# A change to a kernel

A Trainium2 kernel in raw Bass. Each change is traced through the code before it is run; then its result is given, and at the end why.

## The inputs

From the reference program:

~~~python
D_MODEL = 1024
BATCH = 1
SEQ = 512
DEPTH = 2
DEC_BATCH = 1
DEC_SEQ = 64
PAST_LEN = 512
CHUNK = 64
N_A_LAYERS = DEPTH // 2
N_B_LAYERS = DEPTH - N_A_LAYERS
MLSTM_HEADS = 8
MLSTM_QK_DIM = D_MODEL // (2 * MLSTM_HEADS)
MLSTM_V_DIM = D_MODEL // MLSTM_HEADS
MLSTM_IN_WIDTH = 2 * MLSTM_HEADS * MLSTM_QK_DIM + MLSTM_HEADS * MLSTM_V_DIM + D_MODEL + 2 * MLSTM_HEADS
GATE_SOFTCAP = 15.0
SB_HEADS = 8
SB_HEAD_DIM = D_MODEL // SB_HEADS
SB_QUERY_BLOCK = 128
D_FF = 2816
CONV_WIDTH = 3
NORM_EPS = 1e-6
NEG_BIG = -1e30
kernel_name = "yoco_mlstm_stickbreaking_convffn_step"
_drawn_inputs = setup_inputs
def setup_inputs(seed: int = 0) -> dict:
    key = jax.random.key(seed)
    ks = jax.random.split(key, 24)
    f32 = jnp.float32
    D = D_MODEL
    def nrm(k, shape, scale):
        return jax.random.normal(k, shape, f32) * scale
    b_gates = jnp.concatenate([nrm(ks[10], (N_A_LAYERS, MLSTM_HEADS), 0.1),
                               3.0 + nrm(ks[11], (N_A_LAYERS, MLSTM_HEADS), 0.1)], axis=-1)
    return {
        'x_prompt': nrm(ks[0], (BATCH, SEQ, D), 1.0),
        'x_sample': nrm(ks[1], (DEC_BATCH, DEC_SEQ, D), 1.0),
        'cache_k': nrm(ks[2], (DEC_BATCH, PAST_LEN, SB_HEADS, SB_HEAD_DIM), 1.0),
        'cache_v': nrm(ks[3], (DEC_BATCH, PAST_LEN, SB_HEADS, SB_HEAD_DIM), 1.0),
        'state_mlstm_c': nrm(ks[4], (N_A_LAYERS, DEC_BATCH, MLSTM_HEADS, MLSTM_QK_DIM, MLSTM_V_DIM), 0.1),
        'state_mlstm_n': nrm(ks[5], (N_A_LAYERS, DEC_BATCH, MLSTM_HEADS, MLSTM_QK_DIM), 0.1),
        'state_mlstm_m': nrm(ks[6], (N_A_LAYERS, DEC_BATCH, MLSTM_HEADS), 0.5),
        'state_ffn_conv': nrm(ks[7], (DEPTH, DEC_BATCH, CONV_WIDTH - 1, D_FF), 1.0),
        'g_mix_norm': 1.0 + nrm(ks[8], (DEPTH, D), 0.02),
        'w_mlstm_in': nrm(ks[9], (N_A_LAYERS, D, MLSTM_IN_WIDTH), D ** -0.5),
        'b_mlstm_gates': b_gates,
        'g_mlstm_out': 1.0 + nrm(ks[12], (N_A_LAYERS, D), 0.02),
        'w_mlstm_out': nrm(ks[13], (N_A_LAYERS, D, D), D ** -0.5),
        'g_kv_norm': 1.0 + nrm(ks[14], (D,), 0.02),
        'w_kv': nrm(ks[15], (D, 2 * D), D ** -0.5),
        'w_sb_q': nrm(ks[16], (N_B_LAYERS, D, D), D ** -0.5),
        'w_sb_o': nrm(ks[17], (N_B_LAYERS, D, D), D ** -0.5),
        'g_ffn_norm': 1.0 + nrm(ks[18], (DEPTH, D), 0.02),
        'w_ffn_up': nrm(ks[19], (DEPTH, D, 2 * D_FF), D ** -0.5),
        'w_ffn_conv': nrm(ks[20], (DEPTH, CONV_WIDTH, D_FF), CONV_WIDTH ** -0.5),
        'b_ffn_conv': nrm(ks[21], (DEPTH, D_FF), 0.02),
        'w_ffn_down': nrm(ks[22], (DEPTH, D_FF, D), D_FF ** -0.5),
        'g_final': 1.0 + nrm(ks[23], (D,), 0.02),
    }
def setup_inputs(seed=0):
    import zlib
    import numpy as np
    out = dict(_drawn_inputs(seed))
    spreads = {}
    factors = {'state_mlstm_n': 64.0,
     'state_mlstm_m': 3.321,
     'g_mlstm_out': 4.769,
     'g_kv_norm': 8.239,
     'b_ffn_conv': 4.036,
     'g_final': 24.25,
     'cache_k': 10.779,
     'g_ffn_norm': 2.749}
    for name, (base, spread) in spreads.items():
        noise = np.random.default_rng([zlib.crc32(name.encode()), seed]).standard_normal(out[name].shape)
        drawn = base * np.exp(spread * noise) if base else spread * noise
        out[name] = __import__('jax').numpy.asarray(drawn.astype(out[name].dtype))
    for name, factor in factors.items():
        out[name] = (out[name] * factor).astype(out[name].dtype)
    return out
~~~

## The kernel

This version passes the check below. Parts that the changes do not touch are left out, as marked.

~~~python
import concourse.bass as bass
from concourse import mybir
from contextlib import ExitStack
P = 128
D = 1024
TP, TS = 512, 64
T = TP + TS
HALF = T // 2
BANK = 512
KT = D // P
H = 8
DK, DV = D // (2 * H), D // H
DH = D // H
PAST = 512
# ... lines 15 to 17 left out
EPS = 1e-6
CAP = 15.0
NEG_BIG = -1e30
PAIRS = H // 2
IN_BLOCKS, IN_USES = 6, 16
G_LI, G_LF, G_ROWS = 0, 32, 40
C_MIX, C_OUT, C_KV, C_FFN, C_FIN, C_N0 = 0, 16, 24, 32, 48, 56
C_CONV, CONV_ROWS = 60, 88
C_PREV = C_CONV + 2 * CONV_ROWS
C_ALL = C_PREV + 2 * 44
LN_EXP = "natural_log_exp_and_others"
# ... lines 29 to 32 left out
PAR_USE, CONV_USE, GATES_USE = 2, KT + 1, KT + 2
class Pos:
    def __init__(self, const, i=None, stride=0):
        self.const, self.i, self.stride = const, i, stride
    def at(self, k=0, times=1):
        n = (self.const + k) * times
        return n if self.i is None else self.i * (self.stride * times) + n
    def plus(self, k):
        return Pos(self.const + k, self.i, self.stride)
    @property
    def slot(self):
        return self.const % 2
    def turn(self, k=0, times=1):
        n = (self.const // 2 + k) * times
        return n if self.i is None else self.i * (self.stride // 2 * times) + n
class Chain:
    def __init__(self, eng, sem):
        self.eng, self.sem, self.n, self.i, self.k = eng, sem, 0, None, 0
    def link(self, ins):
        ins.then_inc(self.sem, 1)
        self.n += 1
        self.eng.wait_ge(self.sem, self.n if self.i is None else self.i * self.k + self.n)
    def enter(self, i, k):
        self.i, self.k, self.start = i, k, self.n
    def leave(self, turns):
        assert self.n - self.start == self.k, (self.n - self.start, self.k)
        self.i, self.n = None, self.start + self.k * turns
def plan():
    b, u = 0, GATES_USE + 1
    at = {"in": (b, u)}
# ... lines 63 to 78 left out
AT = plan()
LAST_BLOCK = AT["end"][0]
def trunk_kernel(nc, A, O):
    ctx = ExitStack()
    with ctx:
        def sb(name, shape, dt=F32, scope=ctx):
            return scope.enter_context(nc.sbuf_tensor(name, shape, dt))
        def sem(name):
            return ctx.enter_context(nc.semaphore(name))
        def fb(x):
            return x.bitcast(F32)
        x = sb("x", [P, KT, T])
        xh, xl = sb("xh", [P, KT, T], F32R), sb("xl", [P, KT, T], F32R)
        hh, hl = sb("hh", [P, KT, T], F32R), sb("hl", [P, KT, T], F32R)
        wraw = sb("wraw", [P, 2, KT, P])
        whi, wlo = sb("whi", [P, 2, KT, P], F32R), sb("wlo", [P, 2, KT, P], F32R)
        ident, ones = sb("ident", [P, P]), sb("ones", [P, P])
        mean_d, mean_v = sb("mean_d", [P, P]), sb("mean_v", [P, P])
        neg_tri = sb("neg_tri", [P, P])
        neg_tri_r, neg_one_r = sb("neg_tri_r", [P, P], F32R), sb("neg_one_r", [P, P], F32R)
        eps = sb("eps", [P, 1])
        par = sb("par", [P, C_ALL])
        out_half = sb("out_half", [P, KT])
        rstd, rstd_q = sb("rstd", [P, T]), sb("rstd_q", [P, T])
        ssq, sq = sb("ssq", [P, T]), sb("sq", [P, 2, T])
# ... lines 104 to 111 left out
        graw = sb("graw", [P, KT, G_ROWS], scope=setup)
        ghi, glo = sb("ghi", [P, KT, G_ROWS], F32R, setup), sb("glo", [P, KT, G_ROWS], F32R, setup)
        setup.close()
        ml = ExitStack()
# ... lines 116 to 122 left out
        dec, sdec = sb("dec", [P, 4, BANK], scope=ml), sb("sdec", [P, 4, BANK], scope=ml)
        num, nsq = sb("num", [P, 2, T], scope=ml), sb("nsq", [P, T], scope=ml)
        dn, inv = sb("dn", [P, T], scope=ml), sb("inv", [P, T], scope=ml)
        hm = sb("hm", [P, T], scope=ml)
        gwint, gbias = sb("gwint", [H, TS], scope=ml), sb("gbias", [G_ROWS, 1], scope=ml)
# ... lines 128 to 134 stand in the diff
        gb, eb = sb("gb", [P, 2, T], scope=ml), sb("eb", [P, 2, T], scope=ml)
        wint = sb("wint", [P, TS], scope=ml)
        c0s, n0b = sb("c0s", [P, DV], scope=ml), sb("n0b", [P, P], scope=ml)
# ... lines 138 to 147 left out
        sp, prob = sb("sp", [P, 4, BANK], scope=att), sb("prob", [P, 4, BANK], scope=att)
# ... lines 149 to 153 left out
        kfa, qfa, vfa = sb("kfa", [P, 5 * P], scope=att), sb("qfa", [P, T], scope=att), sb("vfa", [P, T], scope=att)
        ktok, vta = sb("ktok", [P, 5, P], scope=att), sb("vta", [P, 2, 5, P], scope=att)
        ck, cv = sb("ck", [P, 4, P], scope=att), sb("cv", [P, 2, 4, P], scope=att)
        ckT = sb("ckT", [P, PAST], scope=att)
        att.close()
        yT = sb("yT", [P, KT, T], scope=late)
        ytok = sb("ytok", [P, 5, D], scope=late)
        factor = sb("factor", [P, 2, 5], scope=late)
        late.close()
        slots = [ctx.enter_context(nc.psum_tensor(f"slot{s}", [P, 2 * BANK], F32)) for s in range(2)]
        Z = ctx.enter_context(nc.psum_tensor("Z", [P, 4 * BANK], F32))
        Zb = Z[:, :].rearrange("p (b n) -> p b n", b=4)
# ... lines 166 to 170 left out
        out_full = sem("out_full")
        out_free = [sem("out_free0"), sem("out_free1")]
        chain_dve, chain_act, chain_pool = sem("chain_dve"), sem("chain_act"), sem("chain_pool")
        passed = sem("passed")
        consts_ready, pads_ready = sem("consts_ready"), sem("pads_ready")
        prow_loaded, conv_loaded = sem("prow_loaded"), sem("conv_loaded")
        x_loaded, g_loaded = sem("x_loaded"), sem("g_loaded")
        gbias_loaded, x2_loaded = sem("gbias_loaded"), sem("x2_loaded")
        g_high, g_split = sem("g_high"), sem("g_split")
        x_high, x_split = sem("x_high"), sem("x_split")
        x_square, x_summed = sem("x_square"), sem("x_summed")
# ... lines 182 to 184 left out
        rows_stored, pair_loaded = sem("rows_stored"), sem("pair_loaded")
# ... lines 186 to 191 stand in the diff
        prev_ready, conv_ready = sem("prev_ready"), sem("conv_ready")
# ... lines 193 to 195 left out
        z_full, z_abs, z_log, z_kept = sem("z_full"), sem("z_abs"), sem("z_log"), sem("z_kept")
        sp_raw, sp_masked, sp_high, sp_split = sem("sp_raw"), sem("sp_masked"), sem("sp_high"), sem("sp_split")
        last_full, last_split = sem("last_full"), sem("last_split")
        negs_ready = sem("negs_ready")
# ... lines 200 to 206 stand in the diff
            return w.rearrange("(k p) n -> p k n", p=P)
        w_in, w_out = by_rows(A["w_mlstm_in"][0]), by_rows(A["w_mlstm_out"][0])
# ... lines 209 to 211 left out
        K_COL, V_COL = H * DK, 2 * H * DK
        O_COL = V_COL + H * DV
        G_COL = O_COL + D
        def ds(start, size=1):
            return slice(start, start + size) if isinstance(start, int) else bass.ds(start, size)
        def fb(ap):
            return ap.bitcast(F32)
        def tile_of(buf, m):
            return buf[:, ds(m), :].rearrange("p a n -> p (a n)")
        def slot(u):
            return slots[u.slot]
# ... lines 223 to 228 left out
        def full(eng, u):
            eng.wait_ge(out_full, u.at(1))
        def copied(eng, u):
            eng.wait_ge(out_free[u.slot], u.turn(2))
# ... lines 233 to 241 left out
        def scaled(phase, which, s, per=1, k=0):
            return Pos(AT[phase][which] + s.const * per + k, s.i, s.stride * per)
        def B(phase, s, per=1, k=0):
            return scaled(phase, 0, s, per, k)
        def U(phase, s, per=1, k=0):
            return scaled(phase, 1, s, per, k)
        def in_pos(i):
            return Pos(AT["in"][0], i, IN_BLOCKS), Pos(AT["in"][1], i, IN_USES)
# ... lines 250 to 256 stand in the diff
        def att_steps(eng, body):
# ... lines 258 to 265 left out
        def _(dma):
            def load_block(b, src, nk=KT):
                dma.wait_ge(w_split, b.at(1))
                apart(dma)
                dma.dma_start(wraw[:, b.slot, 0:nk, :], src).then_inc(w_loaded[b.slot], 16)
# ... lines 271 to 277 left out
            with dma.Fori(0, PAIRS) as i:
                b, _ = in_pos(i)
                load_block(b.plus(0), w_in[:, :, ds(i * P + K_COL, P)])
# ... lines 281 to 286 stand in the diff
                    dma.dma_start(gb[:, e, :], rows_d[ds(i * 2 + e), :].broadcast_to([P, T])).then_inc(pair_loaded, 16)
                    dma.dma_start(eb[:, e, :], rows_d[ds(i * 2 + (e + H)), :].broadcast_to([P, T])).then_inc(pair_loaded, 16)
                    dma.dma_start(wint[e * DK:(e + 1) * DK, :],
# ... lines 290 to 296 stand in the diff
            def load_ffn(layer):
                done = 0
                for t, n in enumerate(THIRDS):
                    up, down = ("up", layer, t), ("down", layer, t)
# ... lines 301 to 309 left out
            def load_head(s, c):
# ... lines 311 to 313 left out
                head = ds(s.at(0, P), P)
                cache = [A[name][0].rearrange("(t p) h d -> p t (h d)", p=P) for name in ("cache_k", "cache_v")]
# ... lines 316 to 322 stand in the diff
                load_block(B("kvq", s, 3, 2), w_q[:, :, head])
            att_steps(dma, load_head)
# ... lines 325 to 331 stand in the diff
                    dma.dma_start(O["y_s"][0, :, :], ytok[0:TS, t, :]).then_inc(y_stored, 16)
            dma.wait_ge(y_stored, 5 * 16)
        @block.tensor
        def _(pe):
            mm = nc.tensor.matmul
            def take(u):
                pe.wait_ge(out_free[u.slot], u.turn(1))
            def product(b, u, rh, rl, tiles=None, nk=KT, lh=whi, ll=wlo, rows=P, ks=None):
                ks = range(nk) if ks is None else ks
                if ks[0] == 0:
                    take(u)
                    if b is not None:
                        pe.wait_ge(w_split, b.at(3))
                for k in ks:
                    if tiles is not None:
                        tiles(k)
                    hi = lh[:, b.slot, k, :] if b is not None else lh[:, k, :]
                    lo = ll[:, b.slot, k, :] if b is not None else ll[:, k, :]
                    for half in range(2):
                        out = slot(u)[0:rows, half * BANK:half * BANK + HALF]
                        cols = slice(half * HALF, (half + 1) * HALF)
                        mm(out, hi, rh[:, k, cols], start=(k == 0), stop=False)
                        mm(out, hi, rl[:, k, cols], start=False, stop=False)
                        last = mm(out, lo, rh[:, k, cols], start=False, stop=(k == nk - 1))
                return last
            def weights_product(b, u, rh, rl, tiles=None, nk=KT):
                product(b, u, rh, rl, tiles, nk).then_inc(out_full, 1)
# ... lines 359 to 397 left out
            def by_tokens(to, src, n=5):
                take(to)
                for t in range(n):
                    w = P if t < 4 else TS
                    last = nc.tensor.transpose(slot(to)[0:w, t * P:(t + 1) * P], src[:, t * P:t * P + w], ident[:, :])
                last.then_inc(out_full, 1)
            with pe.Fori(0, PAIRS) as i:
# ... lines 405 to 410 stand in the diff
                for g, src in enumerate((ga, gwin)):
                    for t in range(5):
                        n = P if t < 4 else TS
# ... lines 414 to 424 stand in the diff
                    rows = slice(e * DK, (e + 1) * DK)
                    pe.wait_ge(sdec_ready, i * 2 + (e + 1))
# ... lines 427 to 435 left out
                    if e == 1:
# ... lines 437 to 440 left out
                        mm(slot(to)[:, TP:T], mean_v[:, :], nsq[:, TP:T], start=True, stop=True).then_inc(out_full, 1)
                    pe.wait_ge(sdec_ready, i * 2 + (e + 2))
# ... lines 443 to 459 stand in the diff
                for j in range(4):
                    mm(slot(to)[:, 0:2 * DV + 1], kw[:, j, :], vtok[:, j, :], start=(j == 0), stop=(j == 3))
                mm(slot(to)[:, BANK:BANK + 2 * DV + 1], kw[0:TS, 4, :], vtok[0:TS, 4, :], start=True,
                   stop=True).then_inc(out_full, 1)
                to = u.plus(U_SSQ[1])
                take(to)
# ... lines 466 to 479 stand in the diff
                        weights_product(B(phase, s), U(phase, s), hh, hl)
            def h_tiles(base):
                return lambda k: pe.wait_ge(h_split, 1 + base + k + 1)
            def ffn_products(layer, n, hbase):
                done = 0
                for t, nt in enumerate(THIRDS):
                    up, down = ("up", layer, t), ("down", layer, t)
# ... lines 487 to 501 left out
            def scores(s):
                if s.const:
                    pe.wait_ge(log_ready, s.at(0))
                else:
                    pe.wait_ge(rstd_ready, 1)
                copied(pe, att_use(s, S_K))
                copied(pe, att_use(s, S_Q))
                for j in range(4):
                    mm(Zb[:, j, 0:TP - P * j], kfa[:, j * P:(j + 1) * P], qfa[:, j * P:TP],
                       start=True, stop=(j < 3))
                copied(pe, att_use(s, S_CKT))
                for j in range(4):
                    mm(Zb[:, 3, P + j * TS:P + (j + 1) * TS], ckT[:, j * P:(j + 1) * P], qfa[:, TP:T],
                       start=False, stop=False)
                mm(Zb[:, 3, P + 4 * TS:P + 5 * TS], kfa[:, TP:TP + P], qfa[:, TP:T], start=False,
                   stop=True).then_inc(z_full, 1)
            def keep_sums(c):
                pe.wait_ge(z_kept, c.at(1))
                pe.wait_ge(sp_split, c.at(1))
                for j in range(4):
                    for n, part in enumerate((sph, spl)):
                        for jp in range(j, 4):
                            mm(Zb[:, j, (jp - j) * P:TP - P * j], (neg_tri_r if jp == j else neg_one_r)[:, :],
                               part[:, jp, 0:TP - P * jp], start=(n == 0 and jp == j), stop=(j < 3 and n == 1 and jp == 3))
                target = Zb[:, 3, P:P + 5 * TS].rearrange("p (j n) -> p j n", j=5)
                for n, part in enumerate((sph, spl)):
                    late_keys = part[:, 3, P:P + 5 * TS].rearrange("p (j n) -> p j n", j=5)
                    mm(target, neg_tri_r[:, :], late_keys, start=False, stop=False)
                    for jp in range(1, 5):
                        last = mm(target[:, 0:jp, :], neg_one_r[:, :],
                                  late_keys[:, jp:jp + 1, :].broadcast_to([P, jp, TS]), start=False,
                                  stop=(n == 1 and jp == 4))
                last.then_inc(log_full, 1)
            def values(c, out, done):
                e = c.const % 2
                pe.wait_ge(prob_ready, c.at(1))
                pe.wait_ge(cv_loaded[e], c.turn(1, 16))
                for j in range(4):
                    mm(out[:, j * P:TP], vta[:, e, j, :], prob[:, j, 0:TP - P * j], start=(j == 0), stop=(j == 3))
                for j in range(4):
                    mm(out[:, TP:T], cv[:, e, j, :], prob[:, 3, P + j * TS:P + (j + 1) * TS],
                       start=(j == 0), stop=False)
                mm(out[:, TP:T], vta[:, e, 4, :], prob[:, 3, P + 4 * TS:P + 5 * TS], start=False,
                   stop=True).then_inc(done, 1)
            def att_step(s, c):
                if s is None:
# ... lines 548 to 564 stand in the diff
                    take(att_use(s, S_AV))
# ... lines 566 to 568 left out
            last_head = Pos(H - 1)
            def heads(k):
                if k == H - 2:
                    copied(pe, att_use(last_head, S_AV))
# ... lines 573 to 579 stand in the diff
            pe.wait_ge(rows_taken, 2 * FT + 1)
            for l in range(2):
                nc.tensor.transpose(slot(u)[0:88, l * P:(l + 1) * P],
# ... lines 583 to 602 stand in the diff
            chain = Chain(dve, chain_dve)
# ... lines 604 to 621 left out
            def replace(b, gain=None):
                split(b.plus(2), gain)
            def norm_split(ev, m, gain):
                dve.wait_ge(x_high, ev.at(1))
                lo, xm, hi = tile_of(xl, m), tile_of(x, m), fb(tile_of(xh, m))
                if gain is None:
                    ins = v.tensor_tensor(lo, xm, hi, ALU.subtract)
                else:
                    ins = v.scalar_tensor_tensor(out=lo, in0=xm, scalar=gain, in1=hi,
# ... lines 631 to 641 left out
            def factored(u, out, factor=rstd):
                full(dve, u)
                v.tensor_tensor(two(out), halves(u), two(factor[:, :]), ALU.mult).then_inc(out_free[u.slot], 1)
            v.memset(Z[:, :], 0.0)
            for m in range(KT + 1):
                if m == PAR_USE:
                    full(dve, Pos(PAR_USE))
# ... lines 649 to 654 stand in the diff
                    v.tensor_copy(x[:, m, :], slot(u)[:, 0:T]).then_inc(out_free[u.slot], 1)
# ... lines 656 to 669 stand in the diff
            v.tensor_copy(par[:, C_CONV:C_ALL], slot(u)[:, 0:C_ALL - C_CONV]).then_inc(out_free[u.slot], 1)
# ... lines 671 to 703 left out
            pair_in(*in_pos(0), 1)
# ... lines 705 to 718 stand in the diff
                dve.wait_ge(cols_ready, i + 1)
                for rows, t0, t1 in ((P, 0, 4), (TS, 4, 5)):
                    last = v.tensor_tensor(
# ... lines 722 to 745 left out
                for e in range(2):
                    dve.wait_ge(s_full, i * 2 + (e + 1))
                    dve.wait_ge(dec_ready, i * 2 + (e + 1))
                    for j in range(4):
# ... lines 750 to 755 stand in the diff
                        mean_square(0)
# ... lines 757 to 771 left out
                v.scalar_tensor_tensor(out=nall[:, 1, ds(i)], in0=n0b[:, 0:1], scalar=decay,
                                       in1=slot(to)[:, BANK + 2 * DV:BANK + 2 * DV + 1], op0=ALU.mult,
                                       op1=ALU.add).then_inc(out_free[to.slot], 1)
                mean_square(1)
# ... lines 776 to 785 stand in the diff
                full(dve, u)
# ... lines 787 to 792 left out
            def ffn_tiles(layer, norm):
                done = 0
                for t, nt in enumerate(THIRDS):
                    first = 2 if t == 0 else 0
                    up, down = ("up", layer, t), ("down", layer, t)
                    def tile(s):
# ... lines 799 to 818 left out
                        chain.link(v.scalar_tensor_tensor(out=acc[:, :], in0=ext[:, 1:T + 3],
                                                          scalar=par[:, ds(tap.at(FT))], in1=acc[:, :],
                                                          op0=ALU.mult, op1=ALU.add))
# ... lines 822 to 831 stand in the diff
                    for f in range(first):
# ... lines 833 to 849 left out
            def att_step(s, c):
# ... lines 851 to 873 left out
                if c is not None:
                    dve.wait_ge(log_full, c.at(1))
                    v.tensor_tensor(prob[:, :, :], prob[:, :, :], Zb[:, :, :], ALU.add).then_inc(log_ready, 1)
                if s is not None:
# ... lines 878 to 883 stand in the diff
                    if s is None:
                        v.tensor_tensor(lo, Z[:, 0:T], hi, ALU.subtract).then_inc(last_split, 1)
# ... lines 886 to 912 stand in the diff
                                      (C_FFN, "g_ffn_norm", "l (t p) -> (l t) p", 16),
# ... lines 914 to 967 left out
            with act.Fori(0, PAIRS) as i:
                b, u = in_pos(i)
                chain.enter(i, 2)
                def decays(e):
# ... lines 972 to 976 left out
                    a(dec[:, 3, P:P + TS], gb[:, e, TP:T], ACT.Exp, bias=acol[:, 4, e:e + 1]).then_inc(dec_exp, 1)
# ... lines 978 to 988 stand in the diff
                def den_square(e):
# ... lines 990 to 1002 left out
                def values_by_tokens(e):
                    to = u.plus(U_V1T if e else U_V0T)
                    full(act, to)
                    for rows, t0, t1 in ((P, 0, 4), (TS, 4, 5)):
                        last = a(vtok[0:rows, t0:t1, e * DV:(e + 1) * DV],
# ... lines 1008 to 1010 left out
                values_by_tokens(1)
# ... lines 1012 to 1022 stand in the diff
                for n in range(2):
                    act.dma_start(states[n][ds(i * P, P), :], cst[:, n, :]).then_inc(state_stored, 16)
# ... lines 1025 to 1056 left out
            def by_tokens(to, dst):
                full(act, to)
                for rows, t0, t1 in ((P, 0, 4), (TS, 4, 5)):
                    last = a(dst[0:rows, t0:t1, :], slot(to)[0:rows, t0 * P:t1 * P].rearrange("p (t d) -> p t d", d=P),
                             ACT.Copy)
                last.then_inc(out_free[to.slot], 1)
# ... lines 1063 to 1069 left out
            act.sem_inc(k_stored, 16)
            act.sem_inc(v_stored, 48)
# ... lines 1072 to 1077 stand in the diff
                    act.wait_ge(log_ready, c.at(1))
                    a(prob[:, :, :], prob[:, :, :], ACT.Exp).then_inc(prob_raw, 1)
# ... lines 1080 to 1088 stand in the diff
                    act.wait_ge(z_full, s.at(1))
                    a(za[:, :, :], Zb[:, :, :], ACT.Abs).then_inc(z_abs, 1)
# ... lines 1091 to 1115 left out
            for n in range(3):
# ... lines 1117 to 1129 stand in the diff
        @block.gpsimd
        def _(pool):
            g = nc.gpsimd
            chain = Chain(pool, chain_pool)
# ... lines 1134 to 1229 left out
def kernel(**inputs):
# ... lines 1231 to 1236 left out
    for name in _INS:
        a = _np.ascontiguousarray(inputs[name])
        arrays[f"in_{name}"] = a
        ins[name] = nc.dram_tensor(f"in_{name}", a.shape, _mybir.dt.from_np(a.dtype), kind="ExternalInput").ap()
# ... lines 1241 to 1245 left out
~~~

## The check

Each version is built for the chip and then run in the instruction-level simulator with its race detector on. The run must end, and the outputs must be finite and agree with the reference within bounds. A version can fail by a data race, a semaphore race, a deadlock, NaN or inf, wrong values, a read of memory that it has not written, or a refusal by the build. The simulator fills memory that was never written with NaN and refuses most reads of bytes that still belong to an earlier tile.

## Change 1, to the kernel above

~~~diff
--- before.py
+++ after.py
@@ -128,7 +128,7 @@
         gm0 = sb("gm0", [H, 1], scope=ml)
         kf, qf = sb("kf", [P, 5 * P], scope=ml), sb("qf", [P, T], scope=ml)
         vf = sb("vf", [P, 2, T], scope=ml)
-        qw = sb("qw", [P, TS], scope=ml)
+        qw, dsum = sb("qw", [P, TS], scope=ml), sb("dsum", [P, TP], scope=ml)
         vtok = sb("vtok", [P, 5, 2 * DV + 1], scope=ml)
         kw = sb("kw", [P, 5, P], scope=ml)
         acol, wcol = sb("acol", [P, 5, 2], scope=ml), sb("wcol", [P, 5, 2], scope=ml)
@@ -186,6 +186,7 @@
         gT_full, cols_ready, qw_ready = sem("gT_full"), sem("cols_ready"), sem("qw_ready")
         dec_exp, dec_ready = sem("dec_exp"), sem("dec_ready")
         s_full, sdec_ready = sem("s_full"), sem("sdec_ready")
+        den_summed = sem("den_summed")
         num_squared, den_ready, den_squared = sem("num_squared"), sem("den_ready"), sem("den_squared")
         inv_ready, tanh_ready, hm_ready = sem("inv_ready"), sem("tanh_ready"), sem("hm_ready")
         state_stored = sem("state_stored")
@@ -200,7 +201,8 @@
         log_full, log_ready = sem("log_full"), sem("log_ready")
         prob_raw, prob_ready = sem("prob_raw"), sem("prob_ready")
         k_stored, v_stored = sem("k_stored"), sem("v_stored")
-        y_ready, mean_full = sem("y_ready"), sem("mean_full")
+        y_ready, y_full = sem("y_ready"), sem("y_full")
+        y_copied = [sem("y_copied0"), sem("y_copied1")]
         factor_raw, factor_ready = sem("factor_raw"), sem("factor_ready")
         y_stored, tail_stored = sem("y_stored"), sem("tail_stored")
         def by_rows(w):
@@ -250,7 +252,7 @@
         (U_K, U_V0, U_V1, U_V0T, U_Q, U_KT, U_V1T, U_O0, U_NUM0, U_DEN0, U_O1, U_SSQ0, U_NUM1, U_DEN1, U_STATE,
          U_SSQ1) = range(IN_USES)
         U_O, U_NUM, U_DEN, U_SSQ = (U_O0, U_O1), (U_NUM0, U_NUM1), (U_DEN0, U_DEN1), (U_SSQ0, U_SSQ1)
-        S_K, S_V, S_KT, S_Q, S_CKT, S_VT, S_AV = range(7)
+        S_K, S_V, S_CKT, S_KT, S_Q, S_VT, S_AV = range(7)
         def att_use(s, which):
             start = 7 * s.const - 1 if s.const else 0
             return Pos(AT["kvq"][1] + start + which, s.i, 7 * s.stride)
@@ -281,6 +283,7 @@
                 load_block(b.plus(1), w_in[:, :, ds(i * (2 * P) + V_COL, P)])
                 load_block(b.plus(2), w_in[:, :, ds(i * (2 * P) + (V_COL + P), P)])
                 load_block(b.plus(3), w_in[:, :, ds(i * P, P)])
+                load_block(b.plus(4), w_in[:, :, ds(i * (2 * P) + O_COL, P)])
                 dma.wait_ge(h_split, i * 2 + 1)
                 dma.wait_ge(rows_stored, 48)
                 for e in range(2):
@@ -290,7 +293,6 @@
                                   wint_d[ds(i * 2 + e), :].broadcast_to([DK, TS])).then_inc(pair_loaded, 16)
                 dma.dma_start(c0s[:, :], A["state_mlstm_c"].rearrange("l b h k v -> (l b h k) v")[ds(i * P, P), :]
                               ).then_inc(pair_loaded, 16)
-                load_block(b.plus(4), w_in[:, :, ds(i * (2 * P) + O_COL, P)])
                 load_block(b.plus(5), w_in[:, :, ds(i * (2 * P) + (O_COL + P), P)])
             def load_square(phase, w):
                 stepwise(dma, KT, lambda s: load_block(B(phase, s), w[:, :, ds(s.at(0, P), P)]))
@@ -316,7 +318,7 @@
                 start = AT["kvq"][1] + 7 * s.const
                 load_block(B("kvq", s, 3, 0), w_kv[:, :, head])
                 load_block(B("kvq", s, 3, 1), w_kv[:, :, ds(s.at(KT, P), P)])
-                dma.wait_ge(out_full, Pos(start - 2, s.i, 7 * s.stride).at(0))
+                dma.wait_ge(out_full, Pos(start - 3, s.i, 7 * s.stride).at(0))
                 dma.dma_start(ck[:, :, :], cache[0][:, :, head]).then_inc(ck_loaded, 16)
                 dma.wait_ge(out_full, Pos(start - 1, s.i, 7 * s.stride).at(0))
                 dma.dma_start(cv[:, e, :, :], cache[1][:, :, head]).then_inc(cv_loaded[e], 16)
@@ -325,7 +327,10 @@
             load_square("o", w_o)
             load_ffn(1)
             for t in range(5):
-                copied(dma, Pos(AT["end"][1] + 1 + t))
+                if t < 2:
+                    dma.wait_ge(y_copied[t], 1)
+                else:
+                    copied(dma, Pos(AT["end"][1] + t))
                 if t < 4:
                     dma.dma_start(O["y_p"][0, t * P:(t + 1) * P, :], ytok[:, t, :]).then_inc(y_stored, 16)
                 else:
@@ -405,6 +410,11 @@
                 b, u = in_pos(i)
                 for k, use in enumerate((U_K, U_V0, U_V1)):
                     weights_product(b.plus(k), u.plus(use), xh, xl)
+                copied(pe, u.plus(U_V0))
+                by_tokens(u.plus(U_V0T), vf[:, 0, :])
+                weights_product(b.plus(3), u.plus(U_Q), xh, xl)
+                copied(pe, u.plus(U_K))
+                by_tokens(u.plus(U_KT), kf)
                 pe.wait_ge(sdec_ready, i * 2 + 1)
                 pe.wait_ge(gate_act, 5)
                 apart(pe)
@@ -414,11 +424,6 @@
                         last = nc.tensor.transpose(Z[0:n, (g * 5 + t) * H:(g * 5 + t + 1) * H],
                                                    src[:, t * P:t * P + n], ident[0:H, 0:H])
                 last.then_inc(gT_full, 1)
-                copied(pe, u.plus(U_V0))
-                by_tokens(u.plus(U_V0T), vf[:, 0, :])
-                weights_product(b.plus(3), u.plus(U_Q), xh, xl)
-                copied(pe, u.plus(U_K))
-                by_tokens(u.plus(U_KT), kf)
                 copied(pe, u.plus(U_V1))
                 by_tokens(u.plus(U_V1T), vf[:, 1, :])
                 for e in range(2):
@@ -443,17 +448,19 @@
                     if e == 0:
                         copied(pe, u.plus(U_V0T))
                     pe.wait_ge(qw_ready, i + 1)
-                    for which in (U_NUM[e], U_DEN[e]):
-                        to = u.plus(which)
-                        take(to)
-                        values = which == U_NUM[e]
-                        for j in range(4):
-                            mm(slot(to)[:, j * P:TP], vtok[:, j, e * DV:(e + 1) * DV] if values else ones[:, :],
-                               sdec[:, j, 0:TP - P * j], start=(j == 0), stop=(j == 3))
-                        mm(slot(to)[:, TP:T], vtok[:, 4, e * DV:(e + 1) * DV] if values else ones[:, :],
-                           sdec[:, 3, P:P + TS], start=True, stop=False)
-                        mm(slot(to)[:, TP:T], c0s[rows, :] if values else n0b[rows, :], qw[rows, :],
-                           start=False, stop=True).then_inc(out_full, 1)
+                    to = u.plus(U_NUM[e])
+                    take(to)
+                    for j in range(4):
+                        mm(slot(to)[:, j * P:TP], vtok[:, j, e * DV:(e + 1) * DV], sdec[:, j, 0:TP - P * j],
+                           start=(j == 0), stop=(j == 3))
+                    mm(slot(to)[:, TP:T], vtok[:, 4, e * DV:(e + 1) * DV], sdec[:, 3, P:P + TS], start=True, stop=False)
+                    mm(slot(to)[:, TP:T], c0s[rows, :], qw[rows, :], start=False, stop=True).then_inc(out_full, 1)
+                    to = u.plus(U_DEN[e])
+                    take(to)
+                    pe.wait_ge(den_summed, i * 2 + (e + 1))
+                    mm(slot(to)[:, 0:TP], ones[:, :], dsum[:, :], start=True, stop=True)
+                    mm(slot(to)[:, TP:T], ones[:, :], sdec[:, 3, P:P + TS], start=True, stop=False)
+                    mm(slot(to)[:, TP:T], n0b[rows, :], qw[rows, :], start=False, stop=True).then_inc(out_full, 1)
                 to = u.plus(U_STATE)
                 take(to)
                 copied(pe, u.plus(U_KT))
@@ -466,14 +473,16 @@
                 pe.wait_ge(num_squared, i * 2 + 2)
                 mm(slot(to)[:, 0:TP], mean_v[:, :], nsq[:, 0:TP], start=True, stop=True)
                 mm(slot(to)[:, TP:T], mean_v[:, :], nsq[:, TP:T], start=True, stop=True).then_inc(out_full, 1)
-            def square(phase, tiles, between=(None, None)):
-                for m in range(2):
-                    product(B(phase, Pos(m)), U(phase, Pos(m)), hh, hl, tiles if m == 0 else None, ks=range(KT - 1))
-                    if between[m] is not None:
-                        between[m]()
-                for m in range(2):
-                    product(B(phase, Pos(m)), U(phase, Pos(m)), hh, hl, tiles if m == 0 else None,
-                            ks=range(KT - 1, KT)).then_inc(out_full, 1)
+            def square(phase, tiles, before_last=None):
+                def part(m, first, end):
+                    return product(B(phase, Pos(m)), U(phase, Pos(m)), hh, hl, None if m else tiles,
+                                   ks=range(first, end))
+                part(0, 0, KT - 1)
+                part(1, 0, KT // 2)
+                if before_last is not None:
+                    before_last()
+                part(0, KT - 1, KT).then_inc(out_full, 1)
+                part(1, KT // 2, KT).then_inc(out_full, 1)
                 with pe.Fori(0, KT // 2 - 1) as i:
                     for e in range(2):
                         s = Pos(2 + e, i, 2)
@@ -548,17 +557,18 @@
                     return
                 weights_product(B("kvq", s, 3, 0), att_use(s, S_K), xh, xl, x_tiles_and_stats(2) if c is None else None)
                 weights_product(B("kvq", s, 3, 1), att_use(s, S_V), xh, xl)
-                if c is not None:
-                    keep_sums(c)
-                copied(pe, att_use(s, S_K))
-                by_tokens(att_use(s, S_KT), kfa)
-                weights_product(B("kvq", s, 3, 2), att_use(s, S_Q), xh, xl)
                 to = att_use(s, S_CKT)
                 take(to)
                 pe.wait_ge(ck_loaded, s.at(1, 16))
                 for t in range(4):
                     last = nc.tensor.transpose(slot(to)[:, t * P:(t + 1) * P], ck[:, t, :], ident[:, :])
                 last.then_inc(out_full, 1)
+                if c is not None:
+                    keep_sums(c)
+                copied(pe, att_use(s, S_K))
+                by_tokens(att_use(s, S_KT), kfa)
+                weights_product(B("kvq", s, 3, 2), att_use(s, S_Q), xh, xl)
+                copied(pe, att_use(s, S_V))
                 by_tokens(att_use(s, S_VT), vfa)
                 scores(s)
                 if c is not None:
@@ -573,7 +583,7 @@
                 if k == H - 1:
                     pe.wait_ge(last_split, 1)
             square("o", heads,
-                   (lambda: keep_sums(last_head), lambda: values(last_head, Z, last_full)))
+                   lambda: (keep_sums(last_head), values(last_head, Z, last_full)))
             ffn_products(1, 3, H + FT)
             u = Pos(AT["end"][1])
             take(u)
@@ -583,20 +593,25 @@
                                     conv_rows[:, l, :, :, :].rearrange("p g r t -> p (g r t)"), ident[:, :])
             nc.tensor.transpose(slot(u)[0:8, 2 * P:3 * P], nall[:, :, :].rearrange("p g i -> p (g i)"),
                                 ident[:, :]).then_inc(out_full, 1)
+            def result(t, out):
+                w = P if t < 4 else TS
+                for m in range(KT):
+                    last = nc.tensor.transpose(out[0:w, m * P:(m + 1) * P], yT[:, m, t * P:t * P + w], ident[:, :])
+                return last
             pe.wait_ge(y_ready, KT)
+            result(0, Z[:, 0:D]).then_inc(y_full, 1)
+            u = Pos(AT["end"][1] + 1)
+            take(u)
+            pe.wait_ge(x_summed, 9 * 4 + 10)
             for t in range(5):
                 w = P if t < 4 else TS
-                u = Pos(AT["end"][1] + 1 + t)
+                last = mm(slot(u)[0:w, t:t + 1], ssq[:, t * P:t * P + w], mean_d[:, 0:1], start=True, stop=True)
+            last.then_inc(out_full, 1)
+            result(1, Z[:, D:2 * D]).then_inc(y_full, 1)
+            for t in range(2, 5):
+                u = Pos(AT["end"][1] + t)
                 take(u)
-                for m in range(KT):
-                    last = nc.tensor.transpose(slot(u)[0:w, m * P:(m + 1) * P], yT[:, m, t * P:t * P + w], ident[:, :])
-                last.then_inc(out_full, 1)
-                if t == 0:
-                    pe.wait_ge(x_summed, 9 * 4 + 10)
-                    for tt in range(5):
-                        wt = P if tt < 4 else TS
-                        last = mm(Z[0:wt, tt:tt + 1], ssq[:, tt * P:tt * P + wt], mean_d[:, 0:1], start=True, stop=True)
-                    last.then_inc(mean_full, 1)
+                result(t, slot(u)).then_inc(out_full, 1)
         @block.vector
         def _(dve):
             v = nc.vector
@@ -649,6 +664,14 @@
                     v.tensor_copy(par[:, 0:C_CONV], slots[0][:, 0:C_CONV]).then_inc(out_free[0], 1)
                     copied(dve, Pos(PAR_USE))
                     chain.link(v.tensor_scalar(out_half[:, :], par[:, C_OUT:C_OUT + KT], 0.5, None, ALU.mult))
+                if m == PAR_USE:
+                    dve.wait_ge(consts_ready, 1)
+                    v.tensor_scalar(neg_one_r[:, :], ones[:, :], -1.0, None, ALU.mult).then_inc(negs_ready, 1)
+                    v.tensor_copy(neg_tri_r[:, :], neg_tri[:, :]).then_inc(negs_ready, 1)
+                    dve.wait_ge(g_loaded, 48)
+                    v.tensor_copy(ghi[:, :, :], graw[:, :, :]).then_inc(g_high, 1)
+                    dve.wait_ge(g_high, 1)
+                    v.tensor_tensor(glo[:, :, :], graw[:, :, :], fb(ghi[:, :, :]), ALU.subtract).then_inc(g_split, 1)
                 if m < KT:
                     u = x_use(m)
                     full(dve, u)
@@ -656,14 +679,6 @@
                 if m >= PAR_USE:
                     done = m - PAR_USE
                     norm_split(Pos(done), done, par[:, C_MIX + done:C_MIX + done + 1])
-                if m == 4:
-                    dve.wait_ge(consts_ready, 1)
-                    v.tensor_scalar(neg_one_r[:, :], ones[:, :], -1.0, None, ALU.mult).then_inc(negs_ready, 1)
-                    v.tensor_copy(neg_tri_r[:, :], neg_tri[:, :]).then_inc(negs_ready, 1)
-                    dve.wait_ge(g_loaded, 48)
-                    v.tensor_copy(ghi[:, :, :], graw[:, :, :]).then_inc(g_high, 1)
-                    dve.wait_ge(g_high, 1)
-                    v.tensor_tensor(glo[:, :, :], graw[:, :, :], fb(ghi[:, :, :]), ALU.subtract).then_inc(g_split, 1)
             norm_split(Pos(KT - 1), KT - 1, par[:, C_MIX + KT - 1:C_MIX + KT])
             u = Pos(CONV_USE)
             full(dve, u)
@@ -705,14 +720,14 @@
             pair_in(*in_pos(0), 2)
             def pair_rest(i):
                 b, u = in_pos(i)
+                v.tensor_scalar(n0b[:, :], ones[:, :], par[:, ds(i + C_N0)], None, ALU.mult)
+                factored(u.plus(U_Q), qf[:, :], rstd_q)
                 dve.wait_ge(gT_full, i + 1)
                 for g, dst in enumerate((acol, wcol)):
                     src = Z[:, g * 5 * H:(g + 1) * 5 * H].rearrange("p (t h) -> p t h", h=H)
                     v.tensor_copy(dst[:, 0:4, :], src[:, 0:4, ds(i * 2, 2)])
                     last = v.tensor_copy(dst[0:TS, 4:5, :], src[0:TS, 4:5, ds(i * 2, 2)])
                 last.then_inc(cols_ready, 1)
-                v.tensor_scalar(n0b[:, :], ones[:, :], par[:, ds(i + C_N0)], None, ALU.mult)
-                factored(u.plus(U_Q), qf[:, :], rstd_q)
                 replace(b.plus(3))
                 to = u.plus(U_KT)
                 full(dve, to)
@@ -750,6 +765,12 @@
                         n = TP - P * j if j < 3 else P + TS
                         last = v.tensor_tensor(sdec[:, j, 0:n], Zb[:, j, 0:n], dec[:, j, 0:n], ALU.mult)
                     last.then_inc(sdec_ready, 1)
+                    dve.wait_ge(sdec_ready, i * 2 + (e + 2))
+                    v.tensor_copy(dsum[:, 0:P], sdec[:, 0, 0:P])
+                    chain.link(v.tensor_tensor(dsum[:, P:TP], sdec[:, 0, P:TP], sdec[:, 1, 0:TP - P], ALU.add))
+                    chain.link(v.tensor_tensor(dsum[:, 2 * P:TP], dsum[:, 2 * P:TP], sdec[:, 2, 0:TP - 2 * P], ALU.add))
+                    v.tensor_tensor(dsum[:, 3 * P:TP], dsum[:, 3 * P:TP], sdec[:, 3, 0:P],
+                                    ALU.add).then_inc(den_summed, 1)
                     factored(u.plus(U_O[e]), tg[:, e, :])
                     replace(b.plus(4 + e))
                     if e == 1:
@@ -776,10 +797,12 @@
                 normalise(1)
                 low(1)
             with dve.Fori(0, PAIRS - 1) as i:
+                chain.enter(i, 4)
                 pair_rest(i)
                 b, u = in_pos(i)
                 for which in range(3):
                     pair_in(b.plus(IN_BLOCKS), u.plus(IN_USES), which)
+            chain.leave(PAIRS - 1)
             pair_rest(PAIRS - 1)
             def residual(phase, s, norm=None, gain=None, next_gain=None):
                 u = U(phase, s)
@@ -822,10 +845,10 @@
                         v.scalar_tensor_tensor(out=acc[:, :], in0=ext[:, 2:T + 4], scalar=par[:, ds(tap.at(2 * FT))],
                                                in1=acc[:, :], op0=ALU.mult, op1=ALU.add).then_inc(conv_ready, 1)
                         factored(uv, val[:, :])
-                        replace(B(up, s, 2, 1))
                         copied(dve, uv)
                         dve.wait_ge(gelu_ready, f.at(1))
                         v.tensor_tensor(hid[:, :], gel[:, :], val[:, :], ALU.mult).then_inc(hid_ready, 1)
+                        replace(B(up, s, 2, 1))
                         dve.wait_ge(hid_ready, f.at(1))
                         dve.wait_ge(h_high, f.at(1 + (H if layer == 0 else 2 * H)))
                         v.tensor_tensor(tile_of(hl, s.at(0)), hid[:, :], fb(tile_of(hh, s.at(0))), ALU.subtract).then_inc(h_split, 1)
@@ -878,6 +901,11 @@
                     replace(B("kvq", s, 3, 1), None if last_head else C_KV)
                     factored(att_use(s, S_Q), qfa[:, :], rstd_q)
                     replace(B("kvq", s, 3, 2), None if last_head else C_KV)
+                if s is not None:
+                    dve.wait_ge(z_abs, s.at(1))
+                    if c is not None:
+                        full(dve, att_use(s, S_AV))
+                    v.tensor_copy(prob[:, :, :], Zb[:, :, :]).then_inc(z_kept, 1)
                 if c is not None:
                     dve.wait_ge(h_high, c.at(1 + H + FT))
                     lo, hi = tile_of(hl, c.at(0)), fb(tile_of(hh, c.at(0)))
@@ -886,27 +914,29 @@
                     else:
                         u = att_use(s, S_AV)
                         v.tensor_tensor(lo, slot(u)[:, 0:T], hi, ALU.subtract).then_inc(out_free[u.slot], 1)
-                if s is not None:
-                    dve.wait_ge(z_abs, s.at(1))
-                    v.tensor_copy(prob[:, :, :], Zb[:, :, :]).then_inc(z_kept, 1)
             att_steps(dve, att_step)
             stepwise(dve, KT, lambda s: residual("o", s, 3, C_FFN + KT))
             ffn_tiles(1, 3)
             dve.wait_ge(factor_raw, 1)
-            mean, raw, out = Z[:, 0:5], factor[:, 0, :], factor[:, 1, :]
+            mean_use = Pos(AT["end"][1] + 1)
+            mean, raw, out = slot(mean_use)[:, 0:5], factor[:, 0, :], factor[:, 1, :]
             chain.link(v.tensor_tensor(out, raw, raw, ALU.mult))
-            chain.link(v.scalar_tensor_tensor(out=out, in0=mean, scalar=EPS, in1=out, op0=ALU.add, op1=ALU.mult))
+            v.scalar_tensor_tensor(out=out, in0=mean, scalar=EPS, in1=out, op0=ALU.add,
+                                   op1=ALU.mult).then_inc(out_free[mean_use.slot], 1)
+            copied(dve, mean_use)
             chain.link(v.tensor_scalar(out, out, -0.5, 1.5, ALU.mult, ALU.add))
             v.tensor_tensor(out, raw, out, ALU.mult).then_inc(factor_ready, 1)
             dve.wait_ge(factor_ready, 1)
-            for t in (1, 3):
-                u = Pos(AT["end"][1] + 1 + t)
-                full(dve, u)
-                v.tensor_scalar(ytok[:, t, :], slot(u)[:, :], out[:, t:t + 1], None, ALU.mult).then_inc(out_free[u.slot], 1)
+            dve.wait_ge(y_full, 2)
+            v.tensor_scalar(ytok[:, 1, :], Z[:, D:2 * D], out[:, 1:2], None, ALU.mult).then_inc(y_copied[1], 1)
+            u = Pos(AT["end"][1] + 3)
+            full(dve, u)
+            v.tensor_scalar(ytok[:, 3, :], slot(u)[:, :], out[:, 3:4], None, ALU.mult).then_inc(out_free[u.slot], 1)
         @block.scalar
         def _(act):
             a = nc.scalar.activation
             chain = Chain(act, chain_act)
+            act.preload_act_table_set(LN_EXP)
             for at, name, dims, n in ((C_MIX, "g_mix_norm", "l (t p) -> (l t) p", 16),
                                       (C_OUT, "g_mlstm_out", "l (t p) -> (l t) p", 8),
                                       (C_KV, "g_kv_norm", "(t p) -> t p", 8),
@@ -978,11 +1008,12 @@
                 def tanh_gate(e):
                     copied(act, u.plus(U_O[e]))
                     a(tg[:, e, :], tg[:, e, :], ACT.Tanh, scale=0.5).then_inc(tanh_ready, 1)
-                def num_den(e):
+                def numerator(e):
                     to = u.plus(U_NUM[e])
                     full(act, to)
                     a(nsq[:, :], slot(to)[:, 0:T], ACT.Square).then_inc(num_squared, 1)
                     a(num[:, e, :], slot(to)[:, 0:T], ACT.Copy).then_inc(out_free[to.slot], 1)
+                def denominator(e):
                     to = u.plus(U_DEN[e])
                     full(act, to)
                     a(dn[:, :], slot(to)[:, 0:T], ACT.Abs).then_inc(out_free[to.slot], 1)
@@ -1012,11 +1043,13 @@
                 decays(0)
                 decays(1)
                 tanh_gate(0)
-                num_den(0)
+                numerator(0)
+                denominator(0)
                 den_square(0)
                 tanh_gate(1)
+                numerator(1)
                 inverse(0)
-                num_den(1)
+                denominator(1)
                 high(0)
                 den_square(1)
                 copied(act, u.plus(U_STATE))
@@ -1072,6 +1105,9 @@
             act.preload_act_table_set(LN_EXP)
             def att_step(s, c):
                 if s is not None:
+                    to = att_use(s, S_CKT)
+                    full(act, to)
+                    a(ckT[:, :], slot(to)[:, 0:PAST], ACT.Copy).then_inc(out_free[to.slot], 1)
                     act.wait_ge(k_stored, s.at(0, 32) + 16)
                     by_tokens(att_use(s, S_KT), ktok)
                 if c is not None:
@@ -1080,9 +1116,6 @@
                 if s is not None:
                     store(0, s, att_use(s, S_KT), ktok, k_stored)
                 if s is not None:
-                    to = att_use(s, S_CKT)
-                    full(act, to)
-                    a(ckT[:, :], slot(to)[:, 0:PAST], ACT.Copy).then_inc(out_free[to.slot], 1)
                     act.wait_ge(v_stored, s.at(0, 32) + 16)
                     by_tokens(att_use(s, S_VT), vta[:, s.const % 2, :, :])
                     store(1, s, att_use(s, S_VT), vta[:, s.const % 2, :, :], v_stored)
@@ -1117,13 +1150,16 @@
                 rows = 88 if n < 2 else 8
                 last = a(tails[0:rows, n, :], slot(u)[0:rows, n * P:(n + 1) * P], ACT.Copy)
             last.then_inc(out_free[u.slot], 1)
-            act.wait_ge(mean_full, 1)
             act.preload_act_table_set(LN_EXP)
-            chain.link(a(factor[:, 0, :], Z[:, 0:5], ACT.Ln, bias=eps[:, 0:1]))
+            u = Pos(AT["end"][1] + 1)
+            full(act, u)
+            chain.link(a(factor[:, 0, :], slot(u)[:, 0:5], ACT.Ln, bias=eps[:, 0:1]))
             a(factor[:, 0, :], factor[:, 0, :], ACT.Exp, scale=-0.5).then_inc(factor_raw, 1)
             act.wait_ge(factor_ready, 1)
-            for t in (0, 2, 4):
-                u = Pos(AT["end"][1] + 1 + t)
+            act.wait_ge(y_full, 1)
+            a(ytok[:, 0, :], Z[:, 0:D], ACT.Copy, scale=factor[:, 1, 0:1]).then_inc(y_copied[0], 1)
+            for t in (2, 4):
+                u = Pos(AT["end"][1] + t)
                 w = P if t < 4 else TS
                 full(act, u)
                 a(ytok[0:w, t, :], slot(u)[0:w, :], ACT.Copy, scale=factor[0:w, 1, t:t + 1]).then_inc(out_free[u.slot], 1)
~~~

### Trace

1. Hunks in order.
 - `dsum` [P, 512] fp32 is added in scope `ml`; semaphores `den_summed`, `y_full`, `y_copied` arrive and `mean_full` leaves.
 - `S_CKT` moves from 4 to 2.
 - The load of block 4 moves ahead of the pair rows; the `ck` wait becomes `start - 3`.
 - The y stores wait on new counters.
 - PE runs V0T, Q and KT before the gate transposes into `Z`.
 - The denominator uses `dsum`.
 - `square` is cut differently; attention transposes `ck` earlier; two result tiles move to `Z` and the mean to a slot.
 - DVE: constants split at m=2, Q before the gate columns, sums with `chain.enter(i, 4)`, `replace` after `hid`, `z_kept` before the head split, new tail.
 - ACT: table preload, numerator and denominator separated, `ckT` copied first, new tail.

2. `dsum` values. Row j of `sdec` holds queries from j*128. `tensor_copy` fills 0:128 and the first add fills 128:512 from rows 0 and 1. The second adds row 2 over 256:512; the third adds `sdec[:, 3, 0:P]` over 384:512. Each column q gets every row j with j*128 <= q, as the four removed matmuls gave. The first add is linked before the second reads it, and the second before the third. The copied range is disjoint from the adds. DVE waits `sdec_ready, i * 2 + (e + 2)` first, the value PE also uses for this head.

3. Can `dsum` be rewritten under PE? Head 1 writes it after `s_full, i * 2 + 2`. PE issues head 1's score matmuls after head 0's denominator, and the Trainium skill's TensorE page says matmuls start and complete in program order. For the next pair, head 0's `s_full` follows denominator 1 likewise. The output `slot(to)[:, 0:TP]` is 512 fp32, one bank; the sample columns open their own group in the second bank. Both operands are fp32 in SBUF, so the operands are legal.

4. Chain numbers. Two links per head make four per trip. Trip 0 waits start+1 to start+4, trip 1 start+5 to start+8, trip 2 start+9 to start+12. `leave(3)` sets n to start+12 and the final `pair_rest` continues from there. `leave` asserts four links; the printed body has exactly four, and the loop previously had no `enter`.

5. Does the earlier block-4 load close a cycle? `load_block(b+4)` waits for block b+2 to be split, which `replace(b+0)` does in `pair_in(i, 0)`. On DVE that follows `pair_rest(i-1)`, whose row loads were issued a trip earlier. The rows of pair i serve decays later. Nothing before `pair_in(i, 0)` needs them in the printed code, so no cycle forms.

6. Gate transposes against Q. The use order is still 0 to 5, then V1T at 6. KT (5) needs V0T (3) freed by ACT, V1T (6) needs Q (4) freed by DVE. DVE now frees Q before waiting `gT_full`, and PE issues Q before the gate transposes; no cycle. `n0b` is rewritten earlier, but DVE had already passed the previous pair's state product, issued after denominator 1.

7. What orders head 0's scores into `Z` after DVE's reads of `Z[:, 0:80]`? Previously those reads preceded the release of Q, so `take(V1T)` implied them. Now Q is released first. The printed `pe.wait_ge(sdec_ready, i * 2 + (e + 1))` is i*2+1 for e=0, already met before the transposes. KT's release follows the reads, and O0 (7) takes that slot, but whether O0 precedes the scores is unseen. Lines 427 to 435 hold the scores and perhaps a `cols_ready` wait; they are left out. This place stays open: a collision in bank 0 of `Z` if nothing there waits.

8. Attention uses. PE order is K, V, CKT, KT, Q, VT, AV, matching 0 to 6. In head 0 K is at 0 and VT at 5; head 1 starts at 6, with AV at 12. `ck` reuse for head 1: start is base+7, the previous CKT is base+2, and the wait for base+4 completed uses covers it. For head 2 start is base+14, previous CKT is base+8, and the wait is for base+11. Those uses belong to the previous head, so no cycle. ACT rewrites `ckT` after `full(CKT)`, behind the previous scores in PE order.

9. `z_kept` moved. The copy into `prob` must follow the previous head's values matmul. `full(dve, att_use(s, S_AV))` waits for exactly that, and `z_abs` keeps ACT's Abs read of `Z` apart. The first step has only the `z_abs` wait, unchanged. AV's slot is released later, yet values do not depend on `z_kept`.

10. `square`. Block 0 runs k 0 to 6 and block 1 runs 0 to 3. Then come the sums and values in `Z`, then k 7 and k 4 to 7. `take` occurs only at k 0, the two open groups sit in different slots, and `heads(7)` waits `last_split` before either block uses tile 7.

11. Other orders. `numerator(1)` rewrites `nsq` after `full(NUM1)`, and SSQ0 (11) precedes NUM1 (12) on PE. `denominator(1)` stays after `inverse(0)`, so `dn` is kept. NUM1 needs O1 freed, done before `mean_square(0)`; no cycle. The moved `replace` in the FFN delays weights only; `gelu_ready` needs none of that split. At m=2, DVE waits `g_loaded`; where those loads are issued is left out.

12. Tail. Let E be the end use. `Z[:, 0:D]` takes banks 0 and 1, `Z[:, D:2*D]` banks 2 and 3. The mean goes to E+1, full to ACT, then DVE after `factor_raw`; DVE frees it and `copied(dve, mean_use)` replaces the link. Results 2, 3, 4 use E+2, E+3, E+4, and all readers and the store loop agree. E+3 needs E+1 freed by DVE, E+4 needs E+2 freed by ACT. Rows 64 to 127 of mean column 4 are not written by the mean matmul. The slot holds the earlier product's values there, where `Z` formerly held attention outputs of either sign; only `factor[0:w]` is used for t=4. Nothing unwritten is read.

13. Weighing. Values, counts and slots agree in all printed places. The riskiest access is head 0's score write to `Z` against the gate-column reads. No printed line closes it, and it turns on lines 427 to 435, so a bank race is the leading failure if one occurs. The riskiest new access fully shown, the rewrite of `dsum`, is closed by `dve.wait_ge(s_full, i * 2 + (e + 1))`. With no printed line proving a fault, the forecast is a pass with marked doubt for that race.

Verdict before the run: it passes the check (chance of passing: 66 in 100).

### Result

The version produced NaN or inf.

~~~text
NonfiniteError: dt.float32@slot1_set:[[1024, 128], [1, 5]]_acted has 35 nan elements, 5.46875%
~~~

## Trying a fix

The message names a ScalarE result over `slot1`: 128 rows, row step 1024, 5 columns, 640 elements, 35 of them NaN (5.46875%). That fits the new `a(factor[:, 0, :], slot(u)[:, 0:5], ACT.Ln, bias=eps[:, 0:1])`. The mean loop has `w = TS` at t=4, so rows 64 to 127 of column 4, 64 elements, keep what an earlier use of that slot left. Step 12 saw this but counted only the final reads. The leftovers are likely a signed product, and `Ln` of a negative is NaN; 35 of 64 is plausible. Moving the mean from `Z` to the slot set it off. A repair can give those rows positive values. Narrowing `Ln` alone would leave `Exp` and the VectorE operations reading unset `factor` rows, so one full-height matmul into column 4 goes first.

~~~diff
--- before.py
+++ after.py
@@ -604,4 +604,5 @@
             take(u)
             pe.wait_ge(x_summed, 9 * 4 + 10)
+            mm(slot(u)[:, 4:5], ssq[:, 0:P], mean_d[:, 0:1], start=True, stop=True)
             for t in range(5):
                 w = P if t < 4 else TS
~~~

The added matmul fills column 4 with means of squares for tokens 0 to 127, and the t=4 matmul then overwrites rows 0 to 63, in TensorE order. `Ln` therefore sees only non-negative means plus `eps`, and the upper rows of `factor` stay finite and unused. Slot counts and semaphores do not change. The double write by one engine is a small risk. A later check may still show a hidden fault, such as the `Z` doubt of step 7 or the new tail copies. Chance of passing: 87 in 100.

The patched version passed the check.

The pass confirms that defined, non-negative rows in column 4 remove the NaN; it does not show what the slot held before, and the try's "likely a signed product" remains a guess at left-out lines. The patch only quiets the check, since no used value changes (not run on a chip). It takes back no part of the change, but adds one matmul. Limiting `Ln`, `Exp` and the VectorE operations to `0:TS` for column 4 would be another way.

## Why change 1 failed

The deciding rule comes from the message: NaN in an activation's result fails the check, even in lanes that nobody uses. A function that is not finite on every input therefore needs defined, suitable values in all the rows it reads.

Before the change the same `Ln` read `Z[:, 0:5]`. Likely norm statistics, all positive, lay there; the lines are left out.

On a chip only the checker's objection would go: the output takes `factor[0:w, 1, t:t + 1]`, and the Trainium skill's VectorE page makes each partition lane independent (not run).

The trace in hindsight. Step 12 reached the place and closed it wrongly. It noted that the rows hold "the earlier product's values", then ended with "only `factor[0:w]` is used for t=4" and "Nothing unwritten is read". Both sentences are true, but neither closes the place: the step assumed that unused lanes cannot fail, though the check also judges values on the way. The full-height `Ln` against a write of `[0:w, ...]` was visible before the run.

The same step claimed that `Z` "formerly held attention outputs of either sign". Had negatives below `-EPS` lain in the rows that `Ln` read, the passing kernel would have met the same NaN. Norm statistics likely use `Z`.

Step 13's "With no printed line proving a fault" missed this access; the used values, counts and slots do agree. The race left open in step 7 is not what the message reports. The patched version leaves the moved gate transposes unchanged and passes the check with its race detector on, so no race was reported there; the lines that would show why are left out.

To carry over. When an instruction that is not finite on every input, such as an activation with Ln, reads more rows than its producer writes, work out what the other rows hold and whether the result stays finite on it, even if those lanes are never used. Moving the result to another buffer changes what those rows hold.
